# A change to a kernel

A Trainium2 kernel in raw Bass. Each change is traced through the code before it is run; then its result is given, and at the end why.

## The inputs

From the reference program:

~~~python
D_MODEL = 1024
BATCH = 1
SEQ = 1024
DEPTH = 1
ATTN_HEADS = 8
HEAD_DIM = 64
KV_GROUPS = 2
HEADS_PER_GROUP = ATTN_HEADS // KV_GROUPS
ATTN_DIM = ATTN_HEADS * HEAD_DIM
KV_DIM = KV_GROUPS * HEAD_DIM
N_NSA_BRANCHES = 3
CMP_BLOCK = 32
CMP_STRIDE = 16
CMP_HIDDEN = 2 * HEAD_DIM
SLC_BLOCK = 64
N_SELECT = 16
WINDOW = 512
Q_BLOCK = 64
FORCE_BONUS = 1000.0
RWKV_HEADS = 8
RWKV_HEAD_DIM = 64
RWKV_DIM = RWKV_HEADS * RWKV_HEAD_DIM
W_LORA = 64
A_LORA = 64
G_LORA = 128
RWKV_MIX_DIM = 3 * RWKV_DIM + W_LORA + A_LORA + G_LORA
N_BRANCHES = 2
D_FF = 4 * D_MODEL
NSA_DIM = ATTN_DIM + 6 * KV_DIM + N_NSA_BRANCHES * ATTN_HEADS
PROJ_DIM = NSA_DIM + RWKV_MIX_DIM + N_BRANCHES * D_MODEL
RMS_EPS = 1e-6
GN_EPS = 64e-5
NEG_INF = -1e30
kernel_name = "nsa_rwkv7_gated_hybrid"
_drawn_inputs = setup_inputs
def setup_inputs(seed: int = 0) -> dict:
    key = jax.random.key(seed)
    ks = jax.random.split(key, 32)
    f32 = jnp.float32
    nrm = lambda k, shape, s: jax.random.normal(k, shape, f32) * s
    L = DEPTH
    ramp = jnp.arange(RWKV_DIM, dtype=f32) / (RWKV_DIM - 1)
    return {
        "x": nrm(ks[0], (BATCH, SEQ, D_MODEL), 1.0),
        "mix_norm": 1.0 + nrm(ks[1], (L, D_MODEL), 0.02),
        "w_in": nrm(ks[2], (L, D_MODEL, PROJ_DIM), D_MODEL ** -0.5),
        "q_gain": 1.0 + nrm(ks[3], (L, HEAD_DIM), 0.02),
        "k_gain": 1.0 + nrm(ks[4], (L, N_NSA_BRANCHES, HEAD_DIM), 0.02),
        "cmp_pos": nrm(ks[5], (L, 2, CMP_BLOCK, HEAD_DIM), 0.1),
        "cmp_w1": nrm(ks[6], (L, 2, CMP_BLOCK * HEAD_DIM, CMP_HIDDEN), (CMP_BLOCK * HEAD_DIM) ** -0.5),
        "cmp_w2": nrm(ks[7], (L, 2, CMP_HIDDEN, HEAD_DIM), CMP_HIDDEN ** -0.5),
        "w_attn_branch": nrm(ks[8], (L, ATTN_DIM, D_MODEL), ATTN_DIM ** -0.5),
        "tok_mix": jax.random.uniform(ks[9], (L, RWKV_MIX_DIM), f32),
        "w0": -6.0 + 5.0 * ramp ** 0.9 + nrm(ks[10], (L, RWKV_DIM), 0.1),
        "w_lora_up": nrm(ks[11], (L, W_LORA, RWKV_DIM), 0.5 * W_LORA ** -0.5),
        "a0": nrm(ks[12], (L, RWKV_DIM), 0.1),
        "a_lora_up": nrm(ks[13], (L, A_LORA, RWKV_DIM), A_LORA ** -0.5),
        "g_lora_up": nrm(ks[14], (L, G_LORA, RWKV_DIM), G_LORA ** -0.5),
        "k_k": 0.85 + nrm(ks[15], (L, RWKV_DIM), 0.02),
        "k_a": 1.0 + nrm(ks[16], (L, RWKV_DIM), 0.02),
        "r_k": nrm(ks[17], (L, RWKV_HEADS, RWKV_HEAD_DIM), 0.1),
        "ln_x_w": 1.0 + nrm(ks[18], (L, RWKV_DIM), 0.02),
        "ln_x_b": nrm(ks[19], (L, RWKV_DIM), 0.02),
        "w_rwkv_branch": nrm(ks[20], (L, RWKV_DIM, D_MODEL), RWKV_DIM ** -0.5),
        "w_out": nrm(ks[21], (L, D_MODEL, D_MODEL), D_MODEL ** -0.5),
        "ffn_norm": 1.0 + nrm(ks[22], (L, D_MODEL), 0.02),
        "w_ffn_up": nrm(ks[23], (L, D_MODEL, D_FF), D_MODEL ** -0.5),
        "w_ffn_down": nrm(ks[24], (L, D_FF, D_MODEL), D_FF ** -0.5),
    }
def setup_inputs(seed=0):
    import zlib
    import numpy as np
    out = dict(_drawn_inputs(seed))
    spreads = {}
    factors = {'mix_norm': 4.429,
     'q_gain': 59.876,
     'k_gain': 64.0,
     'cmp_pos': 31.704,
     'w_lora_up': 17.775,
     'a0': 4.823,
     'k_k': 64.0,
     'k_a': 8.0,
     'ln_x_w': 64.0,
     'ln_x_b': 64.0,
     'ffn_norm': 25.672,
     'cmp_w1': 3.254,
     'cmp_w2': 2.743}
    for name, (base, spread) in spreads.items():
        noise = np.random.default_rng([zlib.crc32(name.encode()), seed]).standard_normal(out[name].shape)
        drawn = base * np.exp(spread * noise) if base else spread * noise
        out[name] = __import__('jax').numpy.asarray(drawn.astype(out[name].dtype))
    for name, factor in factors.items():
        out[name] = (out[name] * factor).astype(out[name].dtype)
    return out
~~~

## The kernel

This version passes the check below. Parts that the changes do not touch are left out, as marked.

~~~python
import numpy as np
import concourse.bass as bass
from concourse import mybir
from contextlib import ExitStack, contextmanager
F32 = mybir.dt.float32
BF16 = mybir.dt.bfloat16
F32R = mybir.dt.float32r
ALU = mybir.AluOpType
ACT = mybir.ActivationFunctionType
AX = mybir.AxisListType
P = 128
T = 1024
D = 1024
KC = D // P
HALF = 512
NH = 8
HD = 64
PAIRS = NH // 2
NQT = T // P
WIN_TILES = 512 // P
NCMP = (T - 32) // 16 + 1
CMP_HID = 128
DFF = 4096
# ... lines 24 to 33 left out
MIXN, FFNN, QG, KG, MU, W0, A0, KK, KA, RKP, LNW, LNB, NPAR = 0, 8, 16, 17, 20, 34, 38, 42, 50, 58, 66, 70, 74
# ... lines 35 to 77 left out
def cleared_semaphores(nc, prefix):
    made = {}
    def sem(name):
        if name not in made:
            made[name] = nc.alloc_semaphore(prefix + name)
        return made[name]
    yield sem
    nc.clear_and_free_semaphores(list(made.values()))
    nc.all_engine_barrier()
# ... lines 87 to 89 left out
    def at(self, off, *shape):
        n = int(np.prod(shape))
        ap = self.t[:, off:off + n]
        if len(shape) == 1:
            return ap
        names = "abcd"[:len(shape)]
        kw = {x: s for x, s in zip(names, shape)}
        return ap.rearrange("p (" + " ".join(names) + ") -> p " + " ".join(names), **kw)
O_CST = 0
O_PAR = O_CST + NCST
# ... lines 100 to 103 left out
WORK = 24064
def par(A, i, n=1):
    return A.at(O_PAR + i, n)
def cst(A, name):
    o, w = _c[name]
    return A.at(O_CST + o, w)
# ... lines 110 to 116 left out
        self.loaded, self.rounded, self.split, self.product = (
            [sem(f"{n}{s}") for s in range(2)] for n in ("loaded", "rounded", "split", "product"))
# ... lines 119 to 153 left out
        last = pe.matmul(out, W[:, s, 1, c, :], hi_of(x)[:, c, cols], start=False, stop=c == chunks - 1)
    return last
HALVES = [slice(h * HALF, (h + 1) * HALF) for h in range(2)]
def norm_and_project(nc, A, PS, x_in, cst_in, par_in, w_in, gates, X, SQ, SUM, U, raw, W, NSA, RJ):
    RSTD = A.at(O_RSTD, 1024)
    n_pairs = w_in.shape[0] // 2
    with ExitStack() as ctx:
        sem = ctx.enter_context(cleared_semaphores(nc, "u_"))
        weights = Weights(sem, w_in, raw, W)
        const_in, squared, summed, rms, rs = (sem(n) for n in ("const", "squared", "summed", "rms", "rs"))
        x = [sem("x0"), sem("x1")]
        hi, lo, added = sem("hi"), sem("lo"), sem("added")
# ... lines 166 to 169 left out
        block = ctx.enter_context(nc.Block())
        @block.sync
        def _(sp):
            weights.load_first(sp)
            weights.load_rest(sp, 0, n_pairs)
        @block.gpsimd
        def _(pool):
            weights.split_all(pool, 0, n_pairs)
        @block.scalar
        def _(act):
# ... lines 180 to 196 left out
            act.activation(RSTD, PS[:, 4:6, :], ACT.Sqrt, scale=1.0 / D, bias=cst(A, "eps")).then_inc(rms, 1)
            with act.Fori(0, KC) as i:
                for s in range(2):
                    for h in range(2):
                        act.wait_ge(scaled[s], 2 * i + h + 1)
                        act.activation(NSA[:, s, HALVES[h]], NSA[:, s, HALVES[h]], ACT.Tanh,
                                       scale=0.5).then_inc(staged[s], 1)
                    act.wait_ge(staged[s], 2 * i + 2)
                    act.dma_start(gates[2 * i + s], NSA[:, s, :]).then_inc(kept[s], 16)
            for s in range(2):
                act.wait_ge(kept[s], 16 * KC)
        @block.tensor
        def _(pe):
            pe.wait_ge(const_in, 32)
            pe.wait_ge(lo, KC)
            pe.wait_ge(added, KC - 1)
            for h in range(2):
                last = pe.matmul(PS[:, 4 + h, :], cst(A, "ones"), SUM[:, HALVES[h]], start=True, stop=True)
            last.then_inc(summed, 1)
            with pe.Fori(0, n_pairs) as i:
                for s in range(2):
                    pe.wait_ge(weights.split[s], i + 1)
                    for h in range(2):
                        pe.wait_ge(free[s], 2 * i + 1)
                        three_passes(pe, PS[:, 2 * s + h, :], W, s, U, HALVES[h]).then_inc(product[s], 1)
        @block.vector
        def _(dve):
            for s in range(2):
                dve.sem_inc(free[s], 1)
            for c in range(KC):
# ... lines 227 to 229 left out
                if c >= 1:
                    dve.wait_ge(squared, c + 1)
                    if c >= 2:
                        dve.wait_ge(added, c - 1)
                    dve.tensor_tensor(SUM, SUM, SQ[:, c % 2, :], ALU.add).then_inc(added, 1)
# ... lines 235 to 252 left out
            for s in range(2):
                dve.wait_ge(kept[s], 16 * KC)
# ... lines 255 to 261 left out
def project_tokens(nc, A, PS, w_in, VT, U, RAW, W):
# ... lines 263 to 265 left out
    with (nc.semaphore("t_loaded") as loaded, nc.semaphore("t_product") as product,
          nc.semaphore("t_out") as out, nc.semaphore("t_tanh") as tanh, nc.semaphore("t_hi") as hi,
          nc.semaphore("t_lo") as lo, nc.semaphore("t_turned") as turned, nc.semaphore("t_rt") as rt,
          nc.Block() as block):
        @block.sync
        def _(sp):
            sp.dma_start(RAW, w_in.rearrange("p (c n) -> p c n", c=KC)).then_inc(loaded, 16)
        @block.tensor
        def _(pe):
            for t in range(NQT):
                last = pe.transpose(SPARE[:, t], RSTD[:, t], cst(A, "ident"))
            last.then_inc(turned, 1)
            pe.wait_ge(rt, 1)
            pe.wait_ge(lo, 1)
            for t in range(NQT):
                cols = slice(t * P, (t + 1) * P)
                for c in range(KC):
                    pe.matmul(PS[:, t, 0:TOKC], hi_of(U)[:, c, cols], W[:, 0, c, :], start=c == 0, stop=False)
                    pe.matmul(PS[:, t, 0:TOKC], hi_of(U)[:, c, cols], W[:, 1, c, :], start=False, stop=False)
                    last = pe.matmul(PS[:, t, 0:TOKC], lo_of(U)[:, c, cols], W[:, 0, c, :], start=False,
                                     stop=c == KC - 1)
                last.then_inc(product, 1)
        @block.vector
        def _(dve):
            dve.wait_ge(turned, 1)
            dve.tensor_copy(RT, SPARE[:, :, 0]).then_inc(rt, 1)
            dve.wait_ge(rt, 1)
            dve.wait_ge(hi, 1)
            dve.tensor_tensor(W[:, 1], RAW, W[:, 0].bitcast(F32), ALU.subtract).then_inc(lo, 1)
            for t in range(NQT):
                dve.wait_ge(product, t + 1)
                dve.tensor_scalar(VT[:, t, :], PS[:, t, 0:TOKC], RT[:, t:t + 1], None, ALU.mult).then_inc(out, 1)
            dve.wait_ge(tanh, 1)
            dve.tensor_scalar(VT[:, :, 256:TOKC], VT[:, :, 256:TOKC], 0.5, 0.5, ALU.mult, ALU.add)
        @block.scalar
        def _(act):
            act.wait_ge(loaded, 16)
# ... lines 303 to 348 stand in the diff
                dve.reciprocal(R[:, n % 2, :], R[:, n % 2, :]).then_inc(inverse, 1)
                dve.wait_ge(inverse, n + 1)
                if i < PAIRS:
                    dve.scalar_tensor_tensor(NSA[:, i, cols], NSA[:, i, cols], GAINS[:, 0:1], R[:, n % 2, :],
                                             ALU.mult, ALU.mult).then_inc(done, 1)
                else:
                    b = i - PAIRS
                    for g in range(2):
                        rows = slice(64 * g, 64 * g + 64)
                        last = dve.scalar_tensor_tensor(KPAD[rows, 2 * b + g, cols], NSA[rows, i, cols],
# ... lines 359 to 400 stand in the diff
            dve.wait_ge(tanh, 1)
            dve.scalar_tensor_tensor(H[0:NCMP], Q[0:NCMP], 1.0, H[0:NCMP], ALU.add, ALU.mult).then_inc(gelu, 1)
            dve.wait_ge(turned, 1)
            dve.tensor_scalar(HT, PS[:, 4, 0:4 * NCMP].rearrange("p (a n) -> p a n", a=4), 0.5, None,
                              ALU.mult).then_inc(turned_out, 1)
            dve.wait_ge(out2, 1)
            dve.tensor_copy(VC[0:NCMP], PS[0:NCMP, 6, 0:2 * HD].rearrange("p (g d) -> p g d", g=2))
            dve.memset(KPC, 0.0).then_inc(step, 1)
            dve.wait_ge(k_root, 1)
            dve.reciprocal(KR, KR).then_inc(step, 1)
            dve.wait_ge(step, 3)
            for g in range(2):
                rows = slice(64 * g, 64 * g + 64)
                dve.scalar_tensor_tensor(KPC[rows, g, :], PS[rows, 5, 0:NCMP], par(A, KG)[rows], KR[rows, :],
# ... lines 415 to 430 stand in the diff
                last = pe.transpose(PS[:, 4, a * NCMP:(a + 1) * NCMP], H[0:NCMP, a, :], cst(A, "ident")[0:NCMP, 0:NCMP])
            last.then_inc(turned, 1)
            pe.wait_ge(turned_out, 1)
            for g in range(2):
                pe.matmul(PS[64 * g:64 * g + 64, 5, 0:NCMP], W2[:, 0, :], HT[:, g, :], start=True, stop=True)
            for g in range(2):
# ... lines 437 to 451 stand in the diff
    PT = WK.at(4096, 2, 14, P)
    PB = WK.at(8192, 2, 1728)
    QB = WK.at(12288, P)
    at = 12416
    IDENTB = WK.at(at, 64).bitcast(BF16)
    DIAGB = WK.at(at + 64, 64).bitcast(BF16)
    WINB = WK.at(at + 128, 64).bitcast(BF16)
    NM = WK.at(at + 192, 2, 3)
    L = WK.at(at + 198, 2, 3)
    RL = WK.at(at + 204, 2, 3)
    SC = WK.at(at + 210, 2, 3)
    OT = WK.at(at + 216, 2, HD)
    CMP, SLC, WIN = 0, 1, 2
# ... lines 465 to 468 left out
    O = PS[:, 7, 0:6 * HD].rearrange("p (g b d) -> p g b d", g=2, b=3)
    FLIP = PS[:, 7, 6 * HD:6 * HD + P]
# ... lines 471 to 521 left out
    with ExitStack() as ctx:
        sem = ctx.enter_context(cleared_semaphores(nc, "a_"))
# ... lines 524 to 530 left out
        inverse = sem("inverse")
        unseen = sem("unseen")
        factor = sem("factor")
        turned = sem("turned")
# ... lines 535 to 538 left out
        stored = sem("stored")
        begun = sem("begun")
        block = ctx.enter_context(nc.Block())
        @block.gpsimd
        def _(pool):
            for dst, name in ((IDENTB, "ident"), (DIAGB, "diagneg"), (WINB, "winneg")):
                last = pool.tensor_copy(dst, cst(A, name))
            last.then_inc(masks, 1)
            def scores(qt, j, g):
                if g == 0:
                    if not (isinstance(j, int) and unit(qt, j, g) == 0):
                        pool.wait_ge(scored_win, unit(qt, j, g))
                    pool.tensor_copy(QB, NSA[:, j, qt * P:(qt + 1) * P]).then_inc(q_copied, 1)
            in_order(pool, scores, nothing, nothing, nothing)
        @block.tensor
        def _(pe):
# ... lines 555 to 586 left out
            def values(qt, j, g):
# ... lines 588 to 597 left out
                for x, (kind, k, _) in enumerate(todo):
                    rows = NCMP if kind == "cmp" else P
# ... lines 600 to 682 left out
        def _(act):
            def scores(qt, j, g):
# ... lines 685 to 690 left out
                act.activation(PB[:, g, 0:(qt + 1) * P], S_slc[:, 0:(qt + 1) * P], ACT.Exp,
                               bias=NM[:, g, SLC:SLC + 1], accum_out=L[:, g, SLC:SLC + 1]).then_inc(exp_slc, 1)
                act.wait_ge(maxed, 3 * u + 3)
                act.activation(PB[:, g, 1024:1024 + (hi - lo) * P], S_win[:, 0:(hi - lo) * P], ACT.Exp,
                               bias=NM[:, g, WIN:WIN + 1], accum_out=L[:, g, WIN:WIN + 1])
                act.activation(PB[:, g, 1664:1664 + NCMP], S_win[:, CMP_AT:CMP_AT + NCMP], ACT.Exp,
                               bias=NM[:, g, CMP:CMP + 1], accum_out=L[:, g, CMP:CMP + 1]).then_inc(exp_win, 1)
# ... lines 698 to 709 left out
def mix_and_lora(nc, A, NV, PS, RJ, DEC, AA, KN, lora_in):
    DIFF = NV.at(4 * 1024, 2, 1024)
    SQ = NV.at(6 * 1024, 2, HALF)
    R = NV.at(7 * 1024, 2, HALF)
    LORA = NV.at(O_VT, HALF)
    HALFB = A.at(O_SMALL, 8)
    order = [12, 13] + list(range(4, 8)) + list(range(0, 4)) + list(range(8, 12))
    with ExitStack() as ctx:
        sem = ctx.enter_context(cleared_semaphores(nc, "m_"))
        loaded, diff, mixed, tanh_in, product, tanh_out, affine = (
            sem(x) for x in ("loaded", "diff", "mixed", "tanhin", "product", "tanhout", "affine"))
        squared, summed, clamped, root, inverse, keyed, half_bias = (
            sem(x) for x in ("squared", "summed", "clamped", "root", "inverse", "keyed", "halfbias"))
        block = ctx.enter_context(nc.Block())
        units = [(j, h) for j in range(PAIRS) for h in range(2)]
        @block.sync
        def _(sp):
            sp.dma_start(LORA, lora_in).then_inc(loaded, 16)
# ... lines 728 to 762 left out
        def _(act):
            for n, (j, h) in enumerate(units):
# ... lines 765 to 767 left out
                act.activation(SQ[:, n % 2, :], RJ[:, 4 + j, h * HALF:(h + 1) * HALF], ACT.Square,
                               scale=par(A, KK + 2 * j)).then_inc(squared, 1)
# ... lines 770 to 775 left out
            for n, (j, h) in enumerate(units):
                cols = slice(h * HALF, (h + 1) * HALF)
                for x, dst in enumerate((DEC, AA)):
                    act.wait_ge(product, 2 * n + x + 1)
                    act.activation(dst[:, j, cols], PS[:, 2 + 2 * x + n % 2, :], ACT.Tanh, scale=0.5,
                                   bias=HALFB[:, 4 * x + j:4 * x + j + 1]).then_inc(tanh_out, 1)
        @block.tensor
        def _(pe):
            for n in range(len(units)):
                pe.wait_ge(squared, n + 1)
                if n >= 2:
                    pe.wait_ge(clamped, n - 1)
                pe.matmul(PS[:, n % 2, :], cst(A, "blockones"), SQ[:, n % 2, :], start=True, stop=True).then_inc(summed, 1)
            pe.wait_ge(loaded, 16)
            pe.wait_ge(tanh_in, 1)
            for n, (j, h) in enumerate(units):
                for x in range(2):
                    if n >= 2:
                        pe.wait_ge(tanh_out, 2 * n + x - 3)
                    rows = slice(64 * x, 64 * x + 64)
                    pe.matmul(PS[:, 2 + 2 * x + n % 2, :], LORA[rows, j * P:(j + 1) * P],
                              RJ[rows, 12, h * HALF:(h + 1) * HALF], start=True, stop=True).then_inc(product, 1)
def rwkv_chunks(nc, A, NV, WK, PS, RJ, DEC, AA, KN):
# ... lines 799 to 818 left out
    L8, TT, X = L2, N2, L1
# ... lines 820 to 840 left out
    units = [(m, h, c) for m in range(4) for h in range(2) for c in range(2)]
    rows = lambda x: slice(64 * x, 64 * x + 64)
    W_LAST = E1[:, :, C - 1:C].to_broadcast([P, 8, C])
    with ExitStack() as ctx:
        sem = ctx.enter_context(cleared_semaphores(nc, "r_"))
        block = ctx.enter_context(nc.Block())
        @block.gpsimd
        def _(pool):
            pool.tensor_copy(flat(V_IN), V8[:, 0, :]).then_inc(sem("v_in"), 1)
            with pool.Fori(1, 8) as it:
                pool.wait_ge(sem("t_v"), it)
                pool.tensor_copy(flat(V_IN), V8[:, it, :]).then_inc(sem("v_in"), 1)
# ... lines 853 to 907 left out
        def _(dve):
# ... lines 909 to 943 left out
            def turn(it, last):
                wait, mul, add, eight, column = tools(it)
# ... lines 946 to 1058 left out
                pe.matmul(PS[:, 4, :], cst(A, "blockones"), flat(E2), start=True, stop=True).then_inc(sem("bonus_sum"), 1)
# ... lines 1060 to 1136 left out
def rwkv_scan(nc, A, NV, PS, RJ, DEC, AA):
    S = NV.at(4 * 1024, 2, PAIRS, C)
    chunk = lambda x, n: x[:, 0:PAIRS, n * C:(n + 1) * C]
    with (nc.semaphore("s_moved") as moved, nc.semaphore("s_state") as state, nc.semaphore("s_read") as read,
          nc.semaphore("s_y") as y_done, nc.Block() as block):
# ... lines 1142 to 1162 left out
        def _(dve):
            dve.memset(S[:, 0], 0.0).then_inc(state, 1)
            def out(n):
                dve.wait_ge(read, n + 1)
                y0 = chunk(RJ.first[:, 4:8, :], n)
                dve.tensor_tensor(y0, y0, PS[:, 2 + n % 2, 0:PAIRS * C].rearrange("p (a b) -> p a b", b=C),
                                  ALU.add).then_inc(y_done, 1)
            for n in range(NCH):
                if n < NCH - 1:
                    dve.wait_ge(moved, n + 1)
                    if n >= 1:
                        dve.wait_ge(read, n)
                    dve.tensor_tensor(S[:, (n + 1) % 2], PS[:, n % 2, 0:PAIRS * C].rearrange("p (a b) -> p a b", b=C),
                                      chunk(AA, n), ALU.add).then_inc(state, 1)
                out(n)
def rwkv_out(nc, A, NV, PS, RJ, g_in):
    GUP = NV.at(O_VT, HALF)
    W = NV.at(4 * 1024, 8, HALF)
    with ExitStack() as ctx:
        sem = ctx.enter_context(cleared_semaphores(nc, "g_"))
        loaded, mean, centred, squared, var, root, inverse, gate, out, step = (
            sem(x) for x in ("loaded", "mean", "centred", "squared", "var", "root", "inverse", "gate", "out", "step"))
        block = ctx.enter_context(nc.Block())
        units = [(j, slice(h * HALF, (h + 1) * HALF)) for j in range(PAIRS) for h in range(2)]
        @block.sync
        def _(sp):
            sp.dma_start(GUP, g_in).then_inc(loaded, 16)
# ... lines 1190 to 1209 left out
        def _(act):
            for n, (j, cols) in enumerate(units):
                act.wait_ge(centred, n + 1)
                if n >= 2:
                    act.wait_ge(var, n - 1)
                act.activation(W[:, n % 2, :], RJ[:, 4 + j, cols], ACT.Square).then_inc(squared, 1)
                act.wait_ge(var, n + 1)
                if n >= 2:
                    act.wait_ge(out, n - 1)
                act.activation(W[:, 2 + n % 2, :], PS[:, 2 + n % 2, :], ACT.Sqrt, scale=1.0 / HD,
                               bias=cst(A, "gneps")).then_inc(root, 1)
        @block.vector
        def _(dve):
# ... lines 1223 to 1228 left out
            for n, (j, cols) in enumerate(units):
# ... lines 1230 to 1232 left out
                R = W[:, 2 + n % 2, :]
# ... lines 1234 to 1242 left out
def merge(nc, A, PS, weights, pairs, gates, Y, M, GT, TMP):
    first, end = pairs
    n_pairs = end - first
    with ExitStack() as ctx:
        sem = ctx.enter_context(cleared_semaphores(nc, "e_"))
# ... lines 1248 to 1253 left out
        block = ctx.enter_context(nc.Block())
        @block.sync
        def _(sp):
            weights.load_rest(sp, first, end)
        @block.gpsimd
        def _(pool):
            weights.split_all(pool, first, end)
        @block.scalar
        def _(act):
            g2 = gates.rearrange("(x n) p t -> n x p t", x=2)
            def load(n, s):
                act.dma_start(GT[:, s], g2[n].rearrange("x p t -> p x t")).then_inc(gate[s], 16)
            def round_m(i):
                for s in range(2):
                    for h in range(2):
                        act.wait_ge(merged[s], 2 * i + h + 1)
                        act.activation(hi_of(M)[:, 2 * i + s, HALVES[h]], TMP[:, s, HALVES[h]], ACT.Copy).then_inc(hi[s], 1)
            for s in range(2):
                load(s, s)
            with act.Fori(1, n_pairs) as i:
                round_m(i - 1)
                for s in range(2):
                    act.wait_ge(free[s], 2 * i + 1)
                    load(2 * i + s, s)
            round_m(n_pairs - 1)
        @block.tensor
        def _(pe):
            with pe.Fori(0, n_pairs) as i:
                for s in range(2):
                    pe.wait_ge(split[s], first + i + 1)
                    pe.wait_ge(free[s], 2 * i + 1)
                    for h in range(2):
                        for x in range(2):
                            out = PS[:, 4 * s + 2 * h + x, :]
                            W = weights.W
                            for c in range(PAIRS * x, PAIRS * x + PAIRS):
                                pe.matmul(out, W[:, s, 0, c, :], hi_of(Y)[:, c, HALVES[h]], start=c == PAIRS * x, stop=False)
                                pe.matmul(out, W[:, s, 0, c, :], lo_of(Y)[:, c, HALVES[h]], start=False, stop=False)
                                last = pe.matmul(out, W[:, s, 1, c, :], hi_of(Y)[:, c, HALVES[h]], start=False,
                                                 stop=c == PAIRS * x + PAIRS - 1)
                        last.then_inc(product[s], 1)
        @block.vector
        def _(dve):
            for s in range(2):
                dve.sem_inc(free[s], 1)
            with dve.Fori(0, n_pairs) as i:
                for s in range(2):
                    dve.wait_ge(gate[s], 16 * i + 16)
                    for h in range(2):
                        dve.wait_ge(product[s], 2 * (first + i) + h + 1)
                        for x in range(2):
                            dve.scalar_tensor_tensor(GT[:, s, x, HALVES[h]], GT[:, s, x, HALVES[h]], 1.0,
                                                     PS[:, 4 * s + 2 * h + x, :], ALU.add, ALU.mult).then_inc(part[s], 1)
                        dve.wait_ge(part[s], 4 * i + 2 * h + 2)
                        dve.tensor_tensor(TMP[:, s, HALVES[h]], GT[:, s, 0, HALVES[h]], GT[:, s, 1, HALVES[h]],
                                          ALU.add).then_inc(merged[s], 1)
# ... lines 1310 to 1313 left out
def split_branches(nc, sources, Y, weights):
    with nc.semaphore("y_hi") as hi, nc.Block() as block:
        @block.sync
        def _(sp):
            weights.load_first(sp)
        @block.scalar
        def _(act):
            for c, x in enumerate(sources):
                act.activation(hi_of(Y)[:, c, :], x, ACT.Copy).then_inc(hi, 1)
        @block.vector
        def _(dve):
            for c, x in enumerate(sources):
                dve.wait_ge(hi, c + 1)
                dve.tensor_tensor(lo_of(Y)[:, c, :], x, hi_of(Y)[:, c, :].bitcast(F32), ALU.subtract)
def project_out(nc, A, PS, weights, pairs, x_in, M, X, H, SQ, SUM):
    first, end = pairs
    n_pairs = end - first
    with ExitStack() as ctx:
        sem = ctx.enter_context(cleared_semaphores(nc, "o_"))
        split, product = weights.split, weights.product
        added = [sem("added0"), sem("added1")]
        x_loaded, hi, squared, lo = sem("x"), sem("hi"), sem("squared"), sem("lo")
        block = ctx.enter_context(nc.Block())
        @block.sync
        def _(sp):
            weights.load_rest(sp, first, end)
        @block.gpsimd
        def _(pool):
            weights.split_all(pool, first, end)
        @block.tensor
        def _(pe):
            with pe.Fori(0, n_pairs) as i:
                for s in range(2):
                    pe.wait_ge(split[s], first + i + 1)
                    for h in range(2):
                        pe.wait_ge(added[s], 2 * i + 1)
                        three_passes(pe, PS[:, 2 * s + h, :], weights.W, s, M, HALVES[h]).then_inc(product[s], 1)
        @block.scalar
        def _(act):
            act.dma_start(X, x_in.rearrange("(c p) t -> p c t", p=P)).then_inc(x_loaded, 16)
            with act.Fori(0, n_pairs) as i:
                for s in range(2):
                    act.wait_ge(added[s], 2 * i + 3)
                    act.activation(hi_of(H)[:, 2 * i + s, :], X[:, 2 * i + s, :], ACT.Copy,
                                   scale=A.at(O_PAR + FFNN, KC)[:, bass.ds(2 * i + s, 1)]).then_inc(hi, 1)
                    act.activation(SQ, X[:, 2 * i + s, :], ACT.Square).then_inc(squared, 1)
        @block.vector
        def _(dve):
            dve.memset(SUM, 0.0).then_inc(lo, 1)
            dve.wait_ge(x_loaded, 16)
            for s in range(2):
                dve.sem_inc(added[s], 1)
            with dve.Fori(0, n_pairs) as i:
                for s in range(2):
                    for h in range(2):
                        dve.wait_ge(product[s], 2 * (first + i) + h + 1)
                        dve.scalar_tensor_tensor(X[:, 2 * i + s, HALVES[h]], PS[:, 2 * s + h, :], 0.5,
                                                 X[:, 2 * i + s, HALVES[h]], ALU.mult, ALU.add).then_inc(added[s], 1)
                    dve.wait_ge(hi, 2 * i + s + 1)
                    dve.scalar_tensor_tensor(lo_of(H)[:, 2 * i + s, :], X[:, 2 * i + s, :],
                                             A.at(O_PAR + FFNN, KC)[:, bass.ds(2 * i + s, 1)],
                                             hi_of(H)[:, 2 * i + s, :].bitcast(F32), ALU.mult, ALU.subtract)
                    dve.wait_ge(squared, 2 * i + s + 1)
                    dve.wait_ge(lo, 2 * i + s + 1)
                    dve.tensor_tensor(SUM, SUM, SQ, ALU.add).then_inc(lo, 1)
def mlp(nc, A, PS, weights, pairs, H, F, X, TMP, R, SUM, out):
    GROUPS = DFF // 1024
    first, end = pairs
    RSTD = A.at(O_RSTD, 1024)
    with ExitStack() as ctx:
        sem = ctx.enter_context(cleared_semaphores(nc, "p_"))
        split, product = weights.split, weights.product
        summed, rms, rs = sem("summed"), sem("rms"), sem("rs")
        scaled = [sem("scaled0"), sem("scaled1")]
        square = [sem("square0"), sem("square1")]
# ... lines 1389 to 1404 stand in the diff
        @block.tensor
        def _(pe):
            for h in range(2):
                last = pe.matmul(PS[:, 4 + h, :], cst(A, "ones"), SUM[:, HALVES[h]], start=True, stop=True)
            last.then_inc(summed, 1)
            def tile(s, src, n, free):
                pe.wait_ge(split[s], first + n + 1)
                for h in range(2):
                    for sem_, count in free:
                        pe.wait_ge(sem_, count)
                    three_passes(pe, PS[:, 2 * s + h, :], weights.W, s, src, HALVES[h]).then_inc(product[s], 1)
            with pe.Fori(0, GROUPS) as g:
                with pe.Fori(0, 4) as i:
                    for s in range(2):
                        tile(s, H, 8 * g + i, [(inner[s], 8 * g + 2 * i + 1), (added[s], 8 * g + 1)])
                for s in range(2):
                    pe.wait_ge(inner[s], 8 * g + 9)
                pe.sem_inc(begun, 1)
                with pe.Fori(0, 4) as i:
                    for s in range(2):
                        tile(s, F, 8 * g + 4 + i, [(added[s], 8 * g + 2 * i + 1)])
        @block.scalar
        def _(act):
            act.wait_ge(summed, 1)
            act.activation(RSTD, PS[:, 4:6, :], ACT.Sqrt, scale=1.0 / D, bias=cst(A, "eps")).then_inc(rms, 1)
            with act.Fori(0, GROUPS) as g:
                with act.Fori(0, 4) as i:
                    for s in range(2):
                        for h in range(2):
                            act.wait_ge(square[s], 8 * g + 2 * i + h + 1)
                            act.activation(hi_of(F)[:, 2 * i + s, HALVES[h]], R[:, h, :], ACT.Copy).then_inc(hi[s], 1)
        @block.vector
        def _(dve):
            for s in range(2):
                dve.sem_inc(inner[s], 1)
                dve.sem_inc(added[s], 1)
# ... lines 1441 to 1443 left out
            with dve.Fori(0, GROUPS) as g:
                with dve.Fori(0, 4) as i:
                    for s in range(2):
                        for h in range(2):
# ... lines 1448 to 1454 left out
                            dve.tensor_tensor(lo_of(F)[:, 2 * i + s, HALVES[h]], R[:, h, :],
                                              hi_of(F)[:, 2 * i + s, HALVES[h]].bitcast(F32),
                                              ALU.subtract).then_inc(inner[s], 1)
                with dve.Fori(0, 4) as i:
                    for s in range(2):
                        for h in range(2):
                            dve.wait_ge(product[s], 2 * first + 16 * g + 8 + 2 * i + h + 1)
                            dve.tensor_tensor(X[:, 2 * i + s, HALVES[h]], PS[:, 2 * s + h, :], X[:, 2 * i + s, HALVES[h]],
                                              ALU.add).then_inc(added[s], 1)
class Tiles:
    def __init__(self, first, second):
        self.first, self.second = first, second
# ... lines 1467 to 1470 left out
def layer(nc, x, cst_in, par_in, w_first, w_tok, w1, w2, pos, lora, g_up, w_last, out):
    gates = nc.dram_tensor("gates", (2 * KC, P, T), F32, kind="Internal").ap()
    def sb(ctx, name, n, dt=F32, side="left"):
        return ctx.enter_context(nc.sbuf_tensor(name, [P, n], dt, side=side))
    def split_pair(ctx, name, side="left"):
        n = 8
        return sb(ctx, name, 2 * n * 1024, F32R, side)[:, :].rearrange("p (x c n) -> p x c n", x=2, c=n)
    def weight_slots(ctx, tag, n, side="left"):
        raw_all = sb(ctx, tag + "raw", n // 2, F32, side)
        raw = raw_all[:, 0:2048].rearrange("p (s c n) -> p s c n", s=2, c=KC)
        W = sb(ctx, tag + "split", n, F32R, side)
        return raw_all, raw, W, W[:, 0:4096].rearrange("p (s x c n) -> p s x c n", s=2, x=2, c=KC)
    with ExitStack() as whole:
        A = Arena(sb(whole, "base", BASE))
        first = sb(whole, "tiles_rk", 8 * 1024)[:, :].rearrange("p (c n) -> p c n", c=8)
        PS = whole.enter_context(nc.psum_tensor("psum", [P, 8, HALF], F32))
        mixing, y_space, last = ExitStack(), ExitStack(), ExitStack()
        second = sb(mixing, "tiles_v", 6 * 1024)[:, :].rearrange("p (c n) -> p c n", c=6)
        NV = Arena(sb(mixing, "attn_tiles", 8 * 1024 + 8 * TOKC))
        RJ = Tiles(first, second)
        NSA = NV.at(0, 8, 1024)
        VT = NV.at(O_VT, 8, TOKC)
        with ExitStack() as phase:
            U = split_pair(phase, "u")
            raw_all, raw, W_all, W = weight_slots(phase, "a", 2 * KC * TOKC)
            SQ = NSA[:, 0:2, :]
            SUM = NSA[:, 2, :]
            norm_and_project(nc, A, PS, x, cst_in, par_in, w_first, gates, first, SQ, SUM, U, raw, W, NSA, RJ)
            project_tokens(nc, A, PS, w_tok, VT, U, raw_all[:, :].rearrange("p (c n) -> p c n", c=KC),
                           W_all[:, :].rearrange("p (x c n) -> p x c n", x=2, c=KC))
        with ExitStack() as phase:
            WK = Arena(sb(phase, "work", WORK))
# ... lines 1503 to 1510 stand in the diff
            KN = WK.at(8192, PAIRS, 1024)
            mix_and_lora(nc, A, NV, PS, RJ, DEC, AA, KN, lora)
            rwkv_chunks(nc, A, NV, WK, PS, RJ, DEC, AA, KN)
            rwkv_scan(nc, A, NV, PS, RJ, DEC, AA)
            rwkv_out(nc, A, NV, PS, RJ, g_up)
        _, raw, _, W = weight_slots(last, "b", 4096, "right")
        sem = whole.enter_context(cleared_semaphores(nc, "w_"))
        weights = Weights(sem, w_last, raw, W)
        Y = split_pair(y_space, "ysplit", "right")
        split_branches(nc, [NSA[:, j, :] for j in range(PAIRS)] + [first[:, 4 + j, :] for j in range(PAIRS)], Y, weights)
        mixing.close()
        with ExitStack() as out_space:
# ... lines 1523 to 1526 left out
            H = split_pair(last, "h", "right")
            SQ = sb(out_space, "squares", 1024)[:, :]
            SUM = A.at(O_RSTD, 1024)
            project_out(nc, A, PS, weights, (4, 8), x, M, first, H, SQ, SUM)
        f_space = whole.enter_context(ExitStack())
        F = split_pair(f_space, "f")
        R = Arena(sb(f_space, "relu", 2048))
# ... lines 1534 to 1538 left out
def cols(v):
    return np.asarray(v).reshape(-1, P).T
def host_layout(x, mix_norm, w_in, q_gain, k_gain, cmp_pos, cmp_w1, cmp_w2, w_attn_branch, tok_mix, w0, w_lora_up,
                a0, a_lora_up, g_lora_up, k_k, k_a, r_k, ln_x_w, ln_x_b, w_rwkv_branch, w_out, ffn_norm,
                w_ffn_up, w_ffn_down):
    W = np.asarray(w_in)[0]
    q = [np.concatenate([W[:, HD * j:HD * j + HD], W[:, HD * (j + 4):HD * (j + 4) + HD]], 1) for j in range(PAIRS)]
    kc, vc, ks, vs, kw, vw = (W[:, 512 + P * i:640 + P * i] for i in range(6))
    gates = W[:, 1280:1304]
    wa = np.asarray(w_attn_branch[0]).reshape(2, PAIRS, HD, D).transpose(1, 0, 2, 3).reshape(-1, D)
    two = lambda v: np.concatenate([v, v])
    twice = lambda v: np.repeat(cols(v), 2, axis=1)
    params = np.concatenate([
        cols(mix_norm[0]), cols(ffn_norm[0]), cols(two(q_gain[0])), *(cols(two(k_gain[0, i])) for i in range(3)),
        cols(tok_mix[0]), cols(w0[0]), cols(a0[0]), twice(k_k[0]), twice(k_a[0]), twice(r_k[0].reshape(-1)),
        cols(ln_x_w[0]), cols(ln_x_b[0])], 1)
    wtok = np.concatenate([vs, vw, gates], 1)
    c = np.ascontiguousarray
    return {
        "x": c(x[0].T), "cst": constants(), "par": c(params),
# ... lines 1559 to 1565 stand in the diff
        "w_last": np.concatenate([np.concatenate([tiles(wa), tiles(w_rwkv_branch[0])], 2), tiles(w_out[0])] + [
            x for g in range(4) for x in (tiles(w_ffn_up[0][:, 1024 * g:1024 * g + 1024]),
                                          tiles(w_ffn_down[0][1024 * g:1024 * g + 1024]))]),
    }
def kernel(**inputs):
    import concourse.bacc as bacc
    from concourse.bass_utils import run_bass_kernel_spmd
    nc = bacc.Bacc("TRN2", target_bir_lowering=False, num_devices=1)
    arrays = host_layout(**{k: np.asarray(v) for k, v in inputs.items()})
    args = [nc.dram_tensor(n, a.shape, mybir.dt.from_np(a.dtype), kind="ExternalInput").ap() for n, a in arrays.items()]
    out = nc.dram_tensor("out", (D, T), F32, kind="ExternalOutput").ap()
# ... lines 1577 to 1579 left out
~~~

## The check

Each version is built for the chip and then run in the instruction-level simulator with its race detector on. The run must end, and the outputs must be finite and agree with the reference within bounds. A version can fail by a data race, a semaphore race, a deadlock, NaN or inf, wrong values, a read of memory that it has not written, or a refusal by the build. The simulator fills memory that was never written with NaN and refuses most reads of bytes that still belong to an earlier tile.

## Change 1, to the kernel above

~~~diff
--- before.py
+++ after.py
@@ -303,46 +303,64 @@
             act.activation(W[:, 0], RAW, ACT.Copy).then_inc(hi, 1)
             act.wait_ge(out, NQT)
             act.activation(VT[:, :, 256:TOKC], VT[:, :, 256:TOKC], ACT.Tanh, scale=0.5).then_inc(tanh, 1)
-def norm_heads(nc, A, WK, PS, NSA, KPAD):
+def norm_and_compress(nc, A, WK, PS, NSA, KPAD, KPC, VC, w1_in, w2_in, pos_in):
     SQ = WK.at(4096, 2, HALF)
     R = WK.at(5120, 2, HALF)
     GAINS = A.at(O_SMALL, 3)
+    W1 = WK.at(6144, 2, 16, CMP_HID)
+    KV = WK.at(10240, 2, 2, 1024)
+    MOVE = WK.at(14336, 2, 1024)
+    POS = WK.at(16384, 2, 32)
+    W2 = WK.at(16448, 2, HD)
+    H = WK.at(16576, 4, CMP_HID)
+    Q = WK.at(17088, 4, CMP_HID)
+    HT = WK.at(17600, 4, NCMP)
+    SQC = WK.at(17852, NCMP)
+    KR = WK.at(17915, NCMP)
     units = [(i, h) for i in range(6) for h in range(2)]
-    with (nc.semaphore("h_sq") as squared, nc.semaphore("h_sum") as summed, nc.semaphore("h_root") as root,
-          nc.semaphore("h_inv") as inverse, nc.semaphore("h_done") as done, nc.semaphore("h_zero") as zero,
-          nc.Block() as block):
+    SHIFTED = 1024 - 16
+    with ExitStack() as ctx:
+        sem = ctx.enter_context(cleared_semaphores(nc, "c_"))
+        squared, summed, root, inverse, done, scale = (sem(n) for n in ("hsq", "hsum", "hroot", "hinv", "hdone", "hscale"))
+        loaded, loaded2, to_move, moved, posed = (sem(n) for n in ("loaded", "loaded2", "tomove", "moved", "posed"))
+        hidden, copied, c_squared, inner, tanh, gelu, turned, turned_out, out2, k_sq, k_sum, k_root, step = (
+            sem(x) for x in ("hidden", "copied", "squared", "inner", "tanh", "gelu", "turned",
+                             "turnedout", "out2", "ksq", "ksum", "kroot", "step"))
+        block = ctx.enter_context(nc.Block())
         @block.gpsimd
         def _(pool):
             for b in range(2):
                 pool.memset(KPAD[64:128, 2 * b, :], 0.0)
                 pool.memset(KPAD[0:64, 2 * b + 1, :], 0.0)
-        @block.scalar
-        def _(act):
-            def root_of(n):
-                act.wait_ge(summed, n + 1)
-                if n >= 2:
-                    act.wait_ge(done, n - 1)
-                act.activation(R[:, n % 2, :], PS[:, n % 2, :], ACT.Sqrt, scale=1.0 / HD,
-                               bias=cst(A, "eps")).then_inc(root, 1)
-            for n, (i, h) in enumerate(units):
-                if n >= 2:
-                    act.wait_ge(summed, n - 1)
-                act.activation(SQ[:, n % 2, :], NSA[:, i, h * HALF:(h + 1) * HALF], ACT.Square).then_inc(squared, 1)
-                if n >= 1:
-                    root_of(n - 1)
-            root_of(len(units) - 1)
-        @block.tensor
-        def _(pe):
-            for n in range(len(units)):
-                pe.wait_ge(squared, n + 1)
-                if n >= 2:
-                    pe.wait_ge(root, n - 1)
-                pe.matmul(PS[:, n % 2, :], cst(A, "blockones"), SQ[:, n % 2, :],
-                          start=True, stop=True).then_inc(summed, 1)
+        @block.sync
+        def _(sp):
+            for half in range(2):
+                sp.dma_start(POS[64 * half:64 * half + 64], pos_in).then_inc(loaded2, 16)
+            sp.dma_start(W2, w2_in).then_inc(loaded2, 16)
+            sp.dma_start(W1, w1_in).then_inc(loaded, 16)
+            for v in range(2):
+                sp.wait_ge(to_move, 2 * v + 2)
+                sp.dma_start(KV[64:128, v, 0, 0:SHIFTED], MOVE[0:64, v, 0:SHIFTED]).then_inc(moved, 16)
+                sp.dma_start(KV[0:64, v, 1, :], MOVE[64:128, v, :]).then_inc(moved, 16)
+            sp.wait_ge(moved, 64)
         @block.vector
         def _(dve):
-            dve.tensor_scalar(GAINS[:, 0:1], par(A, QG), 0.125, None, ALU.mult).then_inc(zero, 1)
-            dve.wait_ge(zero, 1)
+            dve.tensor_scalar(GAINS[:, 0:1], par(A, QG), 0.125, None, ALU.mult).then_inc(scale, 1)
+            def with_position(dst, rows, v, second, done_):
+                at = 16 * second
+                n = 1024 - at
+                dve.tensor_tensor(dst[:, 0:n].rearrange("p (n s) -> p n s", s=16),
+                                  NSA[rows, 6 + v, at:1024].rearrange("p (n s) -> p n s", s=16),
+                                  POS[rows, v, at:at + 16].unsqueeze(1).to_broadcast([64, n // 16, 16]),
+                                  ALU.add).then_inc(done_, 1)
+            low, high = slice(0, 64), slice(64, 128)
+            dve.wait_ge(loaded2, 48)
+            for v in range(2):
+                with_position(MOVE[low, v, :], low, v, 1, to_move)
+                with_position(MOVE[high, v, :], high, v, 0, to_move)
+                with_position(KV[low, v, 0, :], low, v, 0, posed)
+                with_position(KV[high, v, 1, :], high, v, 1, posed)
+            dve.wait_ge(scale, 1)
             for n, (i, h) in enumerate(units):
                 cols = slice(h * HALF, (h + 1) * HALF)
                 dve.wait_ge(root, n + 1)
@@ -359,42 +377,9 @@
                                                         par(A, KG + 1 + b)[rows], R[rows, n % 2, :],
                                                         ALU.mult, ALU.mult)
                     last.then_inc(done, 1)
-def compress(nc, A, WK, PS, NSA, KPC, VC, w1_in, w2_in, pos_in):
-    W1 = WK.at(4096, 2, 32, CMP_HID)
-    KV = WK.at(4096 + 8192, 2, 2, 1024)
-    POS = WK.at(4096 + 12288, 2, 32)
-    W2 = WK.at(4096 + 12288 + 64, 2, HD)
-    H = WK.at(4096 + 12288 + 192, 4, CMP_HID)
-    Q = WK.at(4096 + 12288 + 704, 4, CMP_HID)
-    HT = WK.at(4096 + 12288 + 1216, 4, NCMP)
-    SQ = WK.at(4096 + 12288 + 1216 + 252, NCMP)
-    KR = WK.at(4096 + 12288 + 1216 + 252 + 63, NCMP)
-    with ExitStack() as ctx:
-        sem = lambda n: ctx.enter_context(nc.semaphore("c_" + n))
-        loaded, posed, hidden, copied, squared, inner, tanh, gelu, turned, turned_out, out2, k_sq, k_sum, k_root, step = (
-            sem(x) for x in ("loaded", "posed", "hidden", "copied", "squared", "inner", "tanh", "gelu", "turned",
-                             "turnedout", "out2", "ksq", "ksum", "kroot", "step"))
-        loaded2 = sem("loaded2")
-        block = ctx.enter_context(nc.Block())
-        @block.sync
-        def _(sp):
-            for half in range(2):
-                sp.dma_start(POS[64 * half:64 * half + 64], pos_in).then_inc(loaded2, 16)
-            sp.dma_start(W2, w2_in).then_inc(loaded2, 16)
-            for half in range(2):
-                sp.dma_start(W1[64 * half:64 * half + 64], w1_in).then_inc(loaded, 16)
-        @block.vector
-        def _(dve):
-            dve.wait_ge(loaded2, 48)
-            for v in range(2):
-                src = NSA[:, 6 + v, :].rearrange("p (n s) -> p n s", s=16)
-                for b in range(2):
-                    dve.tensor_tensor(KV[:, v, b, :].rearrange("p (n s) -> p n s", s=16), src,
-                                      POS[:, v, 16 * b:16 * b + 16].unsqueeze(1).to_broadcast([P, 64, 16]),
-                                      ALU.add).then_inc(posed, 1)
             dve.wait_ge(hidden, 4)
-            dve.tensor_copy(H[0:NCMP], PS[0:NCMP, 0:4, 0:CMP_HID]).then_inc(copied, 1)
-            dve.wait_ge(squared, 1)
+            dve.tensor_copy(H[0:NCMP], PS[0:NCMP, 2, :].rearrange("p (a n) -> p a n", a=4)).then_inc(copied, 1)
+            dve.wait_ge(c_squared, 1)
             dve.tensor_scalar(Q[0:NCMP], Q[0:NCMP], 0.044715, 1.0, ALU.mult, ALU.add).then_inc(step, 1)
             dve.wait_ge(step, 1)
             dve.tensor_tensor(Q[0:NCMP], Q[0:NCMP], H[0:NCMP], ALU.mult).then_inc(inner, 1)
@@ -415,16 +400,23 @@
                                          ALU.mult, ALU.mult)
         @block.tensor
         def _(pe):
-            pe.wait_ge(loaded, 32)
-            for v in range(2):
-                pe.wait_ge(posed, 2 * v + 2)
-                for g in range(2):
-                    rows = slice(64 * g, 64 * g + 64)
-                    for p in range(32):
-                        kv = KV[rows, v, p // 16, :].rearrange("p (n s) -> p n s", s=16)
-                        last = pe.matmul(PS[0:NCMP, 2 * v + g, 0:CMP_HID],
-                                         kv[:, p // 16:p // 16 + NCMP, p % 16], W1[rows, v, p, :],
-                                         start=p == 0, stop=p == 31)
+            for n in range(len(units)):
+                pe.wait_ge(squared, n + 1)
+                if n >= 2:
+                    pe.wait_ge(root, n - 1)
+                pe.matmul(PS[:, n % 2, :], cst(A, "blockones"), SQ[:, n % 2, :],
+                          start=True, stop=True).then_inc(summed, 1)
+                if n % 2 == 1 and 3 <= n < 11:
+                    v, g = divmod((n - 3) // 2, 2)
+                    if n == 3:
+                        pe.wait_ge(loaded, 16)
+                    pe.wait_ge(posed, 2 * v + 2)
+                    pe.wait_ge(moved, 32 * v + 32)
+                    kv = KV[:, v, g, :].rearrange("p (n s) -> p n s", s=16)
+                    at = (2 * v + g) * CMP_HID
+                    for p in range(16):
+                        last = pe.matmul(PS[0:NCMP, 2, at:at + CMP_HID], kv[:, 0:NCMP, p], W1[:, v, p, :],
+                                         start=p == 0, stop=p == 15)
                     last.then_inc(hidden, 1)
             pe.wait_ge(gelu, 1)
             for a in range(4):
@@ -437,15 +429,28 @@
                 last = pe.matmul(PS[0:NCMP, 6, g * HD:(g + 1) * HD], HT[:, 2 + g, :], W2[:, 1, :], start=True, stop=True)
             last.then_inc(out2, 1)
             pe.wait_ge(k_sq, 1)
-            pe.matmul(PS[:, 7, 0:NCMP], cst(A, "blockones"), SQ, start=True, stop=True).then_inc(k_sum, 1)
+            pe.matmul(PS[:, 7, 0:NCMP], cst(A, "blockones"), SQC, start=True, stop=True).then_inc(k_sum, 1)
         @block.scalar
         def _(act):
+            def root_of(n):
+                act.wait_ge(summed, n + 1)
+                if n >= 2:
+                    act.wait_ge(done, n - 1)
+                act.activation(R[:, n % 2, :], PS[:, n % 2, :], ACT.Sqrt, scale=1.0 / HD,
+                               bias=cst(A, "eps")).then_inc(root, 1)
+            for n, (i, h) in enumerate(units):
+                if n >= 2:
+                    act.wait_ge(summed, n - 1)
+                act.activation(SQ[:, n % 2, :], NSA[:, i, h * HALF:(h + 1) * HALF], ACT.Square).then_inc(squared, 1)
+                if n >= 1:
+                    root_of(n - 1)
+            root_of(len(units) - 1)
             act.wait_ge(copied, 1)
-            act.activation(Q[0:NCMP], H[0:NCMP], ACT.Square).then_inc(squared, 1)
+            act.activation(Q[0:NCMP], H[0:NCMP], ACT.Square).then_inc(c_squared, 1)
             act.wait_ge(inner, 1)
             act.activation(Q[0:NCMP], Q[0:NCMP], ACT.Tanh, scale=float(np.sqrt(2.0 / np.pi))).then_inc(tanh, 1)
             act.wait_ge(out2, 1)
-            act.activation(SQ, PS[:, 5, 0:NCMP], ACT.Square).then_inc(k_sq, 1)
+            act.activation(SQC, PS[:, 5, 0:NCMP], ACT.Square).then_inc(k_sq, 1)
             act.wait_ge(k_sum, 1)
             act.activation(KR, PS[:, 7, 0:NCMP], ACT.Sqrt, scale=1.0 / HD, bias=cst(A, "eps")).then_inc(k_root, 1)
 def attention(nc, A, WK, PS, NSA, KPAD, KPC, VT, VC):
@@ -1389,16 +1394,17 @@
         hi = [sem("hi0"), sem("hi1")]
         inner = [sem("inner0"), sem("inner1")]
         added = [sem("added0"), sem("added1")]
-        stored = sem("stored")
+        stored = [sem("stored0"), sem("stored1")]
         begun = sem("begun")
         block = ctx.enter_context(nc.Block())
         @block.sync
         def _(sp):
             weights.load_rest(sp, first, end)
+            for n in range(KC):
+                sp.wait_ge(added[n % 2], 8 * (GROUPS - 1) + 2 * (n // 2) + 3)
+                sp.dma_start(out[n * P:(n + 1) * P, :], X[:, n, :]).then_inc(stored[n % 2], 16)
             for s in range(2):
-                sp.wait_ge(added[s], 8 * GROUPS + 1)
-            sp.dma_start(out.rearrange("(c p) t -> p c t", p=P), X).then_inc(stored, 16)
-            sp.wait_ge(stored, 16)
+                sp.wait_ge(stored[s], 16 * KC // 2)
         @block.gpsimd
         def _(pool):
             weights.split_all(pool, first, end)
@@ -1503,8 +1509,7 @@
             KPAD = WK.at(0, 4, 1024)
             KPC = WK.at(22232, 2, NCMP)
             VC = WK.at(22232 + 2 * NCMP, 2, HD)
-            compress(nc, A, WK, PS, NSA, KPC, VC, w1, w2, pos)
-            norm_heads(nc, A, WK, PS, NSA, KPAD)
+            norm_and_compress(nc, A, WK, PS, NSA, KPAD, KPC, VC, w1, w2, pos)
             attention(nc, A, WK, PS, NSA, KPAD, KPC, VT, VC)
             DEC = WK.at(0, PAIRS, 1024)
             AA = WK.at(4096, PAIRS, 1024)
@@ -1559,7 +1564,7 @@
         "w_first": tiles(np.concatenate([W[:, -2 * D:]] + q + [ks, kw, kc, vc] + [
             W[:, NSA_COLS:NSA_COLS + RW_TILES * P]], 1)),
         "w_tok": c(wtok.reshape(KC, P, TOKC).transpose(1, 0, 2).reshape(P, -1)),
-        "w1": c(cmp_w1[0].reshape(2, 32, HD, CMP_HID).transpose(2, 0, 1, 3)),
+        "w1": c(cmp_w1[0].reshape(2, 2, 16, HD, CMP_HID).transpose(1, 3, 0, 2, 4).reshape(P, 2, 16, CMP_HID)),
         "w2": c(cmp_w2[0].transpose(1, 0, 2)),
         "pos": c(cmp_pos[0].transpose(2, 0, 1)),
         "lora": c(np.concatenate([w_lora_up[0], a_lora_up[0]], 0)), "g_up": c(g_lora_up[0]),
~~~

### Trace

**Step 1: hunks in order.**
- `norm_heads` and `compress` become `norm_and_compress`, with new WK offsets for W1, KV and MOVE. Semaphores now come from `cleared_semaphores` under "c_".
- Sync queue: POS twice and W2 on `loaded2`, W1 on `loaded`, then four SBUF-to-SBUF copies on `moved`.
- Vector: `with_position` writes MOVE and half of KV, before the normalising loop.
- Vector: the hidden copy now reads PSUM bank 2 instead of banks 0 to 3.
- Tensor: norm sums in banks 0 and 1, with four 16-step K=128 groups in bank 2 after units 3, 5, 7 and 9.
- Scalar: both activation sequences are joined; SQ becomes SQC in the compress part.
- `mlp`: one output DMA becomes eight, on `stored[0..1]`.
- `layer` makes one call; the host layout of `w1` changes.

**Step 2: space.** Do the WK ranges overlap? KPAD is 0..4096, SQ ends at 5120, R at 6144, W1 (4096 words) at 10240, KV (4096) at 14336, MOVE (2048) at 16384, POS at 16448, W2 at 16576, H at 17088, Q at 17600, HT (252) at 17852, SQC at 17915 and KR at 17978. KPC starts at 22232. The ranges are disjoint and lie below 24064.

**Step 3: the values in KV.** For g=0, low partitions hold head 0 plus the first 16 positions, in `KV[low, v, 0, :]`. High partitions need head 0 shifted by 16 tokens with positions 16..31. `with_position(MOVE[low, v, :], low, v, 1, to_move)` forms it with `at`=16 and n=1008, and the DMA copies 0:1008 to `KV[64:128, v, 0, 0:SHIFTED]`. For g=1, `MOVE[high]` holds the unshifted half and goes to partitions 0..63, while `KV[high, v, 1]` holds the shifted half. The matmul reads `kv[:, 0:NCMP, p]`, whose largest column is 16*62+15 = 1007. Columns 1008 and above of the shifted halves are never written and never read. Each vector instruction uses one partition half for both inputs and the output.

**Step 4: W1.** The host does reshape(2, 2, 16, HD, CMP_HID), giving (v, half, p, d, c), and transpose(1, 3, 0, 2, 4) gives (half, d, v, p, c). Row 64*half+d matches KV's partitions. One DMA fills all 128 partitions, and `pe.wait_ge(loaded, 16)` counts exactly that.

**Step 5: PSUM.** Four groups share bank 2 at columns 0, 128, 256 and 384. Does a later `start` destroy an earlier group? The groups run one after another on the tensor queue. The Trainium skill's PSUM page says the first matmul's flag clears written-bits and not data, so finished sums remain. The vector copy waits `hidden` >= 4, increments made after the units 3, 5, 7 and 9; `divmod((n - 3) // 2, 2)` gives (0,0), (0,1), (1,0), (1,1). Banks 0 and 1, which Scalar reads meanwhile, differ from bank 2. Banks 4 to 7 come after `gelu`.

**Step 6: norm loop.** Unit 0: Square, sum, root, reciprocal, done. At n=2, Scalar waits `summed` >= 1 before overwriting SQ slot 0, and Tensor waits `root` >= 1 before bank 0. At n=11, Tensor waits `root` >= 10. `root_of(11)` waits `done` >= 10 before reusing R slot 1. The zeroed KPAD halves from GpSimd and the Vector halves are complementary, so no order is needed. GAINS is covered by `dve.wait_ge(scale, 1)`.

**Step 7: can it hang?** Tensor at n=3 stops for `posed` 2 and `moved` 32. Vector issues all eight position additions before its first `root` wait and needs only `loaded2` 48. Sync issues those three loads first. No cycle arises; Scalar's later `copied` follows the end of both norm loops.

**Step 8: `posed` and `to_move`.** Each rises by two per v, all from Vector. `sp.wait_ge(to_move, 2 * v + 2)` gives 2, then 4. Increments on completion of one strict-FIFO engine come in order, so 2 means the v=0 pair.

**Step 9: `moved`.** Sync runs, for each v, `sp.wait_ge(to_move, 2 * v + 2)` followed by two DMAs, each `.then_inc(moved, 16)`. For v=0 they bring 32 and for v=1 another 32. Tensor waits `pe.wait_ge(moved, 32 * v + 32)`: 32 for n=3 and n=5, 64 for n=7 and n=9. Is the value 32 reachable only through the v=0 copies? Between the pairs Sync waits only on `to_move` >= 4, which Vector reaches by itself without consulting Tensor or `moved`. The only Sync wait on `moved` is `sp.wait_ge(moved, 64)`, after all four are issued. So all four copies can be in flight at once on one semaphore.

The DMA page says that completion is not FIFO per issuing engine, and that two in-flight DMAs sharing a semaphore let later increments fill an earlier count. For example, one v=0 copy complete (16) plus one v=1 copy complete (16) meets 32 while the other v=0 copy still writes `KV[:, 0, ...]`. The v=0 matmuls then read bytes being written. The wait at 32 can be met by different increments, with no closing line among those printed. The wait at 64 is sound, being the total.

**Step 10: other shared DMA semaphores.** `loaded2` is waited at 48, the total of three. `loaded` has one DMA. Neither has an intermediate threshold.

**Step 11: output in `mlp`.** `added[s]` starts at 1 and gains 8 per group. After the last group's trip i it is 1 + 24 + 2i + 2 = 8*3+2*(n//2)+3, the waited value, whose increments are all Vector's. Four stores per parity give 64 = 16*KC//2, again a total. `load_rest` is issued first, as before.

**Step 12: weighing.** Arithmetic, layout, space and PSUM use hold. The one open place is `moved`: an intermediate threshold over four unordered DMAs. It is a semaphore race by construction, and the stale KV read would be its consequence. The forecast is a reported semaphore race at Tensor's `pe.wait_ge(moved, 32)`; the run would slip through only if copies on one queue were treated as completing in order.

Verdict before the run: it fails with a semaphore race (chance of passing: 22 in 100).

### Result

The version failed with a semaphore race.

~~~text
SemaphoreRace: PE (I-993) waits for semaphore $117 c_moved >= 32, which can be met by SP (I-889) (incremented it to 16), SP (I-890) (incremented it to 32) and also by SP (I-892) (incremented it to 48), SP (I-893) (incremented it to 64): on hardware the wait may pass after either.
~~~

## Trying a fix

Step 9 found this fault. The message's `c_moved >= 32` is Tensor's `v` = 0 wait; SP's I-889 and I-890 are likely the `v` = 0 copies, I-892 and I-893 the `v` = 1 pair. Each pair needs its own semaphore, awaited at its total of 32.

~~~diff
--- before.py
+++ after.py
@@ -323,5 +323,6 @@
         sem = ctx.enter_context(cleared_semaphores(nc, "c_"))
         squared, summed, root, inverse, done, scale = (sem(n) for n in ("hsq", "hsum", "hroot", "hinv", "hdone", "hscale"))
-        loaded, loaded2, to_move, moved, posed = (sem(n) for n in ("loaded", "loaded2", "tomove", "moved", "posed"))
+        loaded, loaded2, to_move, posed = (sem(n) for n in ("loaded", "loaded2", "tomove", "posed"))
+        moved = [sem("moved0"), sem("moved1")]
         hidden, copied, c_squared, inner, tanh, gelu, turned, turned_out, out2, k_sq, k_sum, k_root, step = (
             sem(x) for x in ("hidden", "copied", "squared", "inner", "tanh", "gelu", "turned",
@@ -341,7 +342,8 @@
             for v in range(2):
                 sp.wait_ge(to_move, 2 * v + 2)
-                sp.dma_start(KV[64:128, v, 0, 0:SHIFTED], MOVE[0:64, v, 0:SHIFTED]).then_inc(moved, 16)
-                sp.dma_start(KV[0:64, v, 1, :], MOVE[64:128, v, :]).then_inc(moved, 16)
-            sp.wait_ge(moved, 64)
+                sp.dma_start(KV[64:128, v, 0, 0:SHIFTED], MOVE[0:64, v, 0:SHIFTED]).then_inc(moved[v], 16)
+                sp.dma_start(KV[0:64, v, 1, :], MOVE[64:128, v, :]).then_inc(moved[v], 16)
+            for v in range(2):
+                sp.wait_ge(moved[v], 32)
         @block.vector
         def _(dve):
@@ -412,5 +414,5 @@
                         pe.wait_ge(loaded, 16)
                     pe.wait_ge(posed, 2 * v + 2)
-                    pe.wait_ge(moved, 32 * v + 32)
+                    pe.wait_ge(moved[v], 32)
                     kv = KV[:, v, g, :].rearrange("p (n s) -> p n s", s=16)
                     at = (2 * v + g) * CMP_HID
~~~

Each `moved[v]` receives exactly two increments of 16, so 32 requires both copies of that pair and no other DMA can supply it. Sync waits for both totals before the semaphores are cleared. One more semaphore is needed and no space moves. `stored`, `loaded2` and `loaded` are already awaited at totals. The remaining risk is a second fault that the race report hid, in left-out lines or in values; the printed layout and counts make that unlikely. Chance of passing: 90 in 100.

The patched version passed the check.

The pass confirms that the reported race is gone and that no other fault shows in the simulator; the patched version was not run on a chip. The patch cures the fault: 32 on `moved[v]` is the full total of its pair. It gives up no overlap, since Sync may still issue the `v` = 1 copies before the first pair lands, and costs one more semaphore. That I-889 and I-890 are the `v` = 0 copies, and I-892 and I-893 the `v` = 1 pair, is read from the order of issue. The try said that each pair needs its own semaphore; that is one cure, not the only one. A Sync wait for `moved` >= 32 before the `v` = 1 copies would also order their increments after those that Tensor counts, but would give up the overlap of the two pairs.

## Why change 1 failed

The deciding rule is on the Trainium skill's DMA page: DMAs from one issuing engine need not complete in order, and two in flight on one semaphore can fill an earlier count. Before the change Vector alone wrote `KV`, under `posed`, and the two W1 loads were awaited at their total, `pe.wait_ge(loaded, 32)`. By the same page a chip could be harmed: the v=0 matmuls could read KV bytes not yet landed (not run).

The trace in hindsight. The forecast was right. Step 9 decided it, by asking whether 32 could be reached only through the v=0 copies, and it holds. Recounted: the copies bring 16 each, 64 in all; the highest KV column read is 16*62+15 = 1007; KR ends at 17978, below 22232; the last store waits for 8*3+2*3+3 = 33. The patched version keeps what steps 2 to 8, 10 and 11 closed, so its pass agrees with those closures in the simulator. The trace named no second fault, and none showed.

To carry over. When several DMAs in flight increment one semaphore, check every wait below their total: if an increment that the wait does not count is ordered neither after that wait nor after the increments that it counts, the count does not show which transfer has landed.
